# A change to a kernel

A Trainium2 kernel in raw Bass. Each change is traced through the code before it is run; then its result is given, and at the end why.

## The inputs

From the reference program:

~~~python
D_MODEL = 1024
BATCH = 1
SEQ = 256
DEPTH = 1
CONV_DIM = 512
CONV_WIDTH = 31
GLA_HEADS = 4
GLA_DK = 128
GLA_DV = 256
GLA_LOWRANK = 16
GLA_TAU = 16.0
GLA_CHUNK = 64
QK_DIM = GLA_HEADS * GLA_DK
V_DIM = GLA_HEADS * GLA_DV
N_BRANCH = 2
N_GROUPS = 4
EXPERTS_PER_GROUP = 8
N_EXPERTS = N_GROUPS * EXPERTS_PER_GROUP
TOP_K = 2
D_EXPERT = 512
EPS = 1e-6
N_MOD = 6
IN_SIZES = (2 * CONV_DIM, QK_DIM, QK_DIM, V_DIM, V_DIM, GLA_LOWRANK, N_BRANCH * D_MODEL)
IN_DIM = 2 * CONV_DIM + 2 * QK_DIM + 2 * V_DIM + GLA_LOWRANK + N_BRANCH * D_MODEL
ATTN_GROUPS = ((128, 1), (512, 4), (2048, 16))
N_ATTN_GROUPS = len(ATTN_GROUPS)
HEADS_PER_GROUP = 6
ATTN_HEADS = N_ATTN_GROUPS * HEADS_PER_GROUP
HEAD_DIM = 64
ATTN_WIDTH = ATTN_HEADS * HEAD_DIM
ATTN_OUT_WIDTH = HEADS_PER_GROUP * HEAD_DIM
REL_BUCKETS = 32
REL_MAX_DISTANCE = 2048
POOL_WINDOWS = (2, 4, 8, 16)
POOL_WIDTH = D_MODEL
POOL_GROUP = POOL_WIDTH // len(POOL_WINDOWS)
SSD_INNER = D_MODEL
SSD_HEAD_DIM = 64
def setup_inputs(seed=0):
    out = dict(first_inputs(seed))
    for name, value in second_inputs(seed + 1).items():
        if name != "x":
            out[name + "_2"] = value
    return out
def setup_inputs(seed=0):
    import zlib
    import numpy as np
    out = dict(_drawn_inputs(seed))
    spreads = {}
    factors = {'g_norm1': 3.339,
     'b_dw': 8.0,
     'g_conv_ln': 6.402,
     'b_conv_ln': 8.0,
     'b_conv_pw': 8.0,
     'b_a2': 8.0,
     'g_gla_norm': 6.684,
     'g_norm2': 2.878,
     'b_router_g': 8.0,
     'b_router_e': 8.0,
     'rel_bias_2': 7.733,
     'ln1_g_2': 3.582,
     'b_gate_2': 8.0,
     'ssd_conv_b_2': 4.74,
     'ssd_norm_w_2': 6.52,
     'ln2_g_2': 4.694,
     'ffn_conv_b_2': 4.837,
     'final_g_2': 25.873,
     'ssd_d_2': 49.206}
    for name, (base, spread) in spreads.items():
        noise = np.random.default_rng([zlib.crc32(name.encode()), seed]).standard_normal(out[name].shape)
        drawn = base * np.exp(spread * noise) if base else spread * noise
        out[name] = __import__('jax').numpy.asarray(drawn.astype(out[name].dtype))
    for name, factor in factors.items():
        out[name] = (out[name] * factor).astype(out[name].dtype)
    return out
~~~

## The kernel

This version passes the check below. Parts that the changes do not touch are left out, as marked.

~~~python
from contextlib import ExitStack
import concourse.bass as bass
from concourse import mybir
import numpy as np
F32 = mybir.dt.float32
F32R = mybir.dt.float32r
U32 = mybir.dt.uint32
ALU = mybir.AluOpType
ACT = mybir.ActivationFunctionType
AX = mybir.AxisListType.X
P = 128
S = 256
# ... lines 13 to 15 left out
NS = 3
SLOT = 2048
NU = 4
UNIT = 1024
WIDE = 4096
# ... lines 21 to 30 left out
CONSTS = [("ident", 128), ("ones", 128), ("sel", 6), ("u128", 128), ("before", 128), ("invcnt", 4 * 256), ("iota", 64), ("down4", 4)]
CONSTS1 = [("u64", 128), ("masks", 7 * 128), ("oh", 3 * 384)]
CAP = 32
def spans(table):
    at, out = 0, {}
# ... lines 36 to 45 left out
def constants():
    c = np.zeros((P, NCONST), np.float32)
    def put(name, v):
        at, n = CONST_AT[name]
        c[:v.shape[0], at:at + n] = v
    i = np.arange(P)
    put("ident", np.eye(P))
    put("ones", np.ones((P, P)))
    le = i[:, None] <= i[None, :]
    same = i[:, None] // 64 == i[None, :] // 64
    put("u64", (le & same) / 16.0)
    put("u128", le * 1.0)
# ... lines 58 to 62 left out
    put("masks", np.concatenate(ms, 1) * 1.0)
    t = np.arange(S) + 1
    put("invcnt", np.broadcast_to(np.concatenate([1.0 / np.minimum(t, w) for w in WINDOWS]), (P, 4 * S)))
    dist = 255 - np.arange(384)
    nf = np.maximum(dist, 1).astype(np.float32)
    large = 16 + (np.log(nf / np.float32(16)) / np.float32(np.log(2048 / 16)) * np.float32(16)).astype(np.int32)
    bucket = np.where(dist < 16, np.maximum(dist, 0), np.minimum(large, 31))
    oh = np.zeros((33, 3, 384))
    for g, (w, dil) in enumerate(((128, 1), (512, 4), (2048, 16))):
        ok = (dist >= 0) & (dist <= w) & (dist % dil == 0)
        oh[bucket[ok], g, np.arange(384)[ok]] = 1.0
        oh[32, g, ~ok] = -1e30
# ... lines 75 to 81 stand in the diff
    def __init__(self, name):
        self.name, self.sem, self.at, self.count = name, None, {}, 0
    def up(self, label=None, by=1):
        self.count += by
        self.at[label] = self.count
        return self.sem, by
    def __getitem__(self, label):
        return self.sem, self.at.get(label, 1)
    def now(self):
        return self.sem, self.count
class Blank:
    def skip(self, *a, **k):
# ... lines 94 to 105 left out
def build(nc, T, out, scratch):
    ctx = ExitStack()
    with ctx:
# ... lines 109 to 112 left out
        ARENA = 40870
        FINE = 12288
        arena = ctx.enter_context(nc.sbuf_tensor("arena", [P, ARENA], F32))
        with nc.sbuf_tensor("fine1", [P, FINE], F32R) as fine1:
            pass
        with nc.sbuf_tensor("above", [P, FINE], F32) as above:
            pass
        fine2 = ctx.enter_context(nc.sbuf_tensor("fine2", [P, FINE], F32R))
        idxb = ctx.enter_context(nc.sbuf_tensor("idxb", [P, 17], U32))
# ... lines 122 to 125 left out
        def flat(v):
            names = "abcd"[:len(v.shape) - 1]
            return v.rearrange(f"p {' '.join(names)} -> p ({' '.join(names)})")
        top = [0]
        def buf(n, *shape, at=None):
            if at is None:
                at = top[0]
                top[0] += n
            assert at + n <= ARENA, (at, n)
            v = arena[:, at:at + n]
            return shaped(v, *shape) if shape else v
# ... lines 137 to 140 left out
        ring = [buf(SLOT) for _ in range(NS)]
        xbase = top[0]
# ... lines 143 to 155 left out
        aacc_at = top[0]
        aacc = buf(1024, 2, 512)
        base = top[0]
        sq = shaped(flat(xT), 8, 256)
        consts1_at = top[0]
# ... lines 161 to 163 left out
        q_at = top[0]
# ... lines 165 to 170 left out
        early_at = ARENA - 3 * WIDE
        assert top[0] <= early_at
        St = buf(3072, 3, 4, 256, at=early_at)
        qb = buf(1024, 4, 256, at=early_at + 3072)
        top[0] = early_at + WIDE
# ... lines 176 to 180 left out
        attn = buf(1024, 2, 4, 128, at=xbase)
        kdT = buf(1024, 2, 4, 128, at=xbase + 1024)
        a1 = tmpm[:, 0:256]
        oh = shaped(flat(u)[:, 0:1152], 3, 384)
        rep = shaped(scr[:, 0:1152], 3, 384)
        lgT = shaped(scr[:, 2048:3072], 2, 512)
        lx = shaped(scr[:, 3072:4096], 2, 512)
        *es, eb, qe, ke = (scr[:, 1024 * i:1024 * i + 1024] for i in range(5))
        qf, kf, bf = flat(q), flat(kk), flat(bcs)
        dec = small[:, 0:16]
        dec3 = shaped(dec, 4, 4)
        ss = small[:, 16:24]
        rs = small[:, 24:32]
        on = shaped(scr[:, 1024:3072], 2, 1024)
        junk = tmpm[:, 256:512]
        mu = tmpm[:, 0:256]
# ... lines 197 to 203 stand in the diff
            return consts[:, at:at + n] if at < NCONST0 else consts1[:, at - NCONST0:at - NCONST0 + n]
        ident, ones, u128, before = (const(n) for n in ("ident", "ones", "u128", "before"))
        invcnt = shaped(const("invcnt"), 4, 256)
        iota = const("iota")
        down4 = const("down4")
        sel = const("sel")
        eps = col("eps")
        u64 = const("u64")
        masks = shaped(const("masks"), 7, 128).bitcast(U32)
        rtab, wa2 = col("rtab", 0, 18), col("w_a2", 0, 512)
        wr = shaped(col("w_r", 0, 288), 8, 36)
        wa1 = shaped(col("w_a1", 0, 128), 8, 16)
        wdt = shaped(col("w_dt", 0, 128), 8, 16)
        top[0] = base
        lgc = buf(256)
        rt = shaped(buf(256), 2, P)
        gm, wg, mx, oh4, t4, ex, sel8, m8, oi, o1, o2, om, ws, tmp = (rt[:, :, a:a + n] for a, n in (
            (0, 1), (1, 1), (2, 1), (4, 4), (8, 4), (12, 4), (16, 8), (24, 8), (32, 2), (40, 8), (48, 8), (56, 8), (64, 8), (72, 32)))
        comb = buf(64, 2, 32)
        mask = buf(64, 2, 32)
        rank = buf(64, 2, 32)
# ... lines 225 to 246 stand in the diff
        merged = u
        dtx = buf(32)
        dtt = buf(192)
        dx, dl, da, dcs, dd = (dtt[:, 32 * i:32 * i + 32] for i in range(5))
        an = dtt[:, 160:176]
        gate_b = [buf(2048, 8, 256) for _ in range(2)]
        zs = buf(2048, 8, 256)
        p0 = buf(8 * 264, 8, 264)
        base2 = top[0]
        q2 = buf(2304, 9, 256)
        k2 = buf(2304, 9, 256)
# ... lines 258 to 266 left out
        top[0] = base2
        over = top[0]
        top[0] = over + 768
        p1, p2 = (buf(8 * 264, 8, 264) for _ in range(2))
        pd = buf(2048, 8, 256)
        py = shaped(flat(p0)[:, 0:2048], 8, 256)
        xb = buf(12 * 259, 12, 259)
        xc = buf(3072, 12, 256)
        top[0] = over
# ... lines 276 to 279 left out
        ys = shaped(flat(xb)[:, 0:2048], 8, 256)
# ... lines 281 to 283 left out
        assert top[0] <= over + 768 + 2 * 2112 + 2048
        top[0] = base2
# ... lines 286 to 292 left out
        pieces, at_piece, loads, load_at = [], {}, [], {}
        def add_load(name, src, kt, n):
            slot = len(loads) % NS
            load_at[name] = len(loads)
# ... lines 297 to 313 left out
        add_pieces("w_out", T["w_out"][0], 0, 1024)
        LOADS1, PIECES1 = len(loads), len(pieces)
# ... lines 316 to 334 left out
        w_down = [add_load(("down", i), down[256 * i:256 * i + 256, :].rearrange("(t p) n -> p t n", p=P), 2, 1024)
                  for i in range(11)]
        fines = (fine1, fine2)
        x_hi = [shaped(f[:, 0:2048], 8, 256) for f in fines]
        x_lo = [shaped(f[:, 2048:4096], 8, 256) for f in fines]
        w_parts = [[[f[:, 4096 + UNIT * (2 * i + j):4096 + UNIT * (2 * i + j) + UNIT] for j in range(2)] for i in range(NU)]
                   for f in fines]
        FACTOR = dict(q="u1", k="u1", gt="u1", a="u1", r="u1", v="u1", gates="u1", gla_o="og", w_out="merged1",
                      q2="u2", k2="u2", v2="u2", pool="u2", z="u2", gate0="u2", xbc="u2", gate1="u2", gate2="u2",
                      w_b="py", w_c="ys", w_o="merged2", up="u3")
        FIRST = dict(u1="q", og="gla_o", merged1="w_out", u2="q2", py="w_b", ys="w_c", merged2="w_o", u3="up")
        BEFORE = dict(og=("gates", 7), merged1=("gla_o", 3), py=("gate2", 3), ys=("w_b", 3), merged2=("w_c", 3), u3=("w_o", 3))
# ... lines 347 to 358 stand in the diff
            n = 12 * quad + i
            return n % NW, wides[n % NW].rearrange("p (e t n) -> p e t n", e=2, t=4 if i < 8 else 2), n
        def general_of(e0, i):
            n = 96 + 3 * e0 + i
            kt, cs = ((8, 512), (8, 512), (4, 1024))[i]
            at = GENERAL[n % NG]
            return at, shaped(wides[at], kt, cs), n
        x_in, consts_in, cols_in, consts1_in, oh_in = (signal(n) for n in ("x_in", "consts_in", "cols_in", "consts1_in", "oh_in"))
        consts_late, cols_late = signal("consts_late"), signal("cols_late")
        row_out, rep_out, toep_in, final_in = (signal(n) for n in ("bias_row_out", "bias_rows_out", "toep_in", "final_row_in"))
        out_written = [signal(f"out_written{i}") for i in range(4)]
        ada_in = [signal(f"ada_in{i}") for i in range(9)]
        ring_in = [signal(f"ring_in{i}") for i in range(NS)]
        wide_in = [signal(f"wide_in{i}") for i in range(NW)]
        general_in = [signal(f"general_in{i}") for i in range(NW)]
        h_in, ada_row_v, normed, scaled_v, x_lo_v, w_lo_v, out_v = (signal(n) for n in (
            "h_in", "ada_rows_by_vector", "normed", "scaled_by_vector", "x_lo", "w_lo_by_vector", "pieces_out_by_vector"))
        mod_out, logit, cum, decay_v, masked, states_out, conv, lnorm_v, o_norm, og_out = (signal(n) for n in (
            "mod_out", "decay_logits", "cumulated", "decay_by_vector", "masked", "states_out", "conv_taps",
            "layer_norm_by_vector", "o_normed", "o_gated"))
        route, gathered, hid_v, expert_v, general_v, moe_h = (signal(n) for n in (
# ... lines 380 to 387 left out
        rep_on, softplus, decay_a, kd_out, lnorm_a, o_sq, o_norm_a, act_on = (signal(n) for n in (
# ... lines 389 to 396 left out
        x_turned, norm_sum, ada_sum, ada_mod, rep_made, products_of, small_made, scores, kd_turned, states, ln_sum, o_made, on_turned, conv_out = (
            signal(n) for n in ("x_turned", "norm_sum", "ada_sum", "ada_mod", "bias_rows_made", "products", "decay_in", "scores", "kd_turned",
# ... lines 399 to 410 left out
        def lo_done(n, half):
            return w_lo_v[n, half]
        def out_of(name):
            return out_v if name in ON_VECTOR else out_a
        def ada_slot(f):
# ... lines 416 to 421 left out
            return (f - 24) % 3, ada_slots2[(f - 24) % 3], f - 3 if f >= 27 else None
# ... lines 423 to 438 left out
        def tensor_program(e):
# ... lines 440 to 460 left out
            def make_first(p, half, bank):
                name, ph = FACTOR[p.name], int(p.n >= PIECES1)
# ... lines 463 to 472 left out
                if half:
                    for kt in range(KT):
                        e.wait_ge(*x_lo_v[name, "tile", kt])
# ... lines 476 to 478 left out
            def make(half_at):
                p, half = pieces[half_at // 2], half_at % 2
                ph = int(p.n >= PIECES1)
# ... lines 482 to 493 left out
                if first:
                    e.wait_ge(*x_lo_v[FACTOR[p.name], half])
# ... lines 496 to 508 left out
            def advance(name, n):
                for _ in range(n):
                    assert pieces[state["split"] // 2].name == name, (pieces[state["split"] // 2].name, name)
# ... lines 512 to 543 left out
            def norm(i, squares=sq):
# ... lines 545 to 551 left out
                ins.then_inc(*norm_sum.up(i))
# ... lines 553 to 616 left out
            for li in range(7):
# ... lines 618 to 635 left out
                if li == 4:
                    ada_sums(10)
                    bank = misc(route, "bias")
# ... lines 639 to 685 left out
            e.wait_ge(*conv["taps"])
# ... lines 687 to 705 left out
            e.wait_ge(*act_on["conv"])
            for m0 in range(0, 8, 2):
                bank = misc(out_v, ("pw", m0))
                if m0 % 4 == 0:
                    e.wait_ge(*ring_in[load_at["pw", m0 // 4] % NS]["pw", m0 // 4])
# ... lines 711 to 716 left out
            bank = misc(route, "bias row")
            e.wait_ge(*route["bias"])
# ... lines 719 to 727 left out
            advance("w_out", 2)
            ada_sums(15)
            advance("w_out", 2)
            flush()
            bank = misc(rstd_a, 1)
            raw = misc(route, "columns")
            def raw_logits(pair):
                e.wait_ge(*out_v["w_out", pair])
# ... lines 736 to 745 left out
            e.wait_ge(*route["wr"])
# ... lines 747 to 751 left out
            sum_squares(6, False).then_inc(*norm_sum.up(1))
# ... lines 753 to 763 left out
            bank = take(1, route, "count")
            spin(4, bank)
            e.wait_ge(*route["mask"])
            e.wait_ge(*consts_late[0])
            e.matmul(bank[:, 0:64], before, flat(mask), start=True, stop=False, skip_group_check=True)
            e.matmul(bank[:, 32:64], ones, mask[:, 0, :], start=False, stop=True, skip_group_check=True).then_inc(*router.up("ranks"))
            def gather_tokens(quad, gs=(0, 1)):
                for g in gs:
                    bank = take(2 + g, gathered, (quad, g))
                    for j in range(4):
                        k = 4 * g + j
                        for tc in range(2):
                            ins = e.matmul(bank[:, j * P:j * P + P], uT[:, tc, k * P:k * P + P],
# ... lines 777 to 779 left out
            e.wait_ge(*route["hot", 0])
# ... lines 781 to 783 left out
            for quad in range(8):
                i = quad % 2
                if quad == 4:
                    e.wait_ge(*route["flag"])
                    reg = e.alloc_register()
                    e.reg_load(reg, idxb[0:1, 16:17])
# ... lines 790 to 809 left out
                if quad == 0:
                    ada_to_mod(2, bank=4)
                    e.wait_ge(*route["hot"])
# ... lines 813 to 823 left out
                ob = [take(2 + n, (expert_a, expert_v)[n], ("ye", quad)) for n in range(2)]
                e.wait_ge(*hidT_out[quad])
                if quad == 7:
                    for k in range(4):
                        s, _, n = wide_of(quad, 8 + k)
                        slot = shaped(wides[s], 4, 1024)
# ... lines 830 to 850 left out
                for m in range(8):
                    if quad == 0 and m % 2 == 0:
                        take(4 + m // 2, moe_h, m + 1)
                    if m == 0:
                        e.wait_ge(*expert_a["ye", quad])
                    if m == 4:
                        e.wait_ge(*expert_v["ye", quad])
                    if quad == m == 0:
                        e.wait_ge(*mod_out[2])
                    ins = e.matmul(banks[4 + m // 2][:, (m % 2) * 256:(m % 2) * 256 + 256], ye[:, i, m * P:m * P + P],
                                   sendT[:, i, :], start=quad == 0 and m % 2 == 0, stop=quad == 7, skip_group_check=True)
                    if quad == 7 and m % 2 and m < 7:
                        ins.then_inc(*sent.up(("end", m)))
                ins.then_inc(*sent.up(quad))
            with e.If_ne(reg, 0):
                for tc in range(2):
                    ins = as_row(banks[0][:, 256 + tc * P:256 + tc * P + P], tc)
                ins.then_inc(*general_t.up("row"))
                e.wait_ge(*route["combO"])
                for tc in range(2):
                    ins = e.transpose(banks[0][0:32, tc * P:tc * P + P], combO[:, tc, :], ident)
                ins.then_inc(*general_t.up("combT"))
                e.wait_ge(*general_v["combT"])
                for e0 in range(0, NE, 2):
                    bank = banks[1 + e0 // 2 % 3]
                    if e0 >= 6:
                        e.wait_ge(*general_v["combB", e0 - 6])
                    for j in range(2):
                        ins = e.matmul(bank[:, j * 256:j * 256 + 256], ident[0:32, e0 + j:e0 + j + 1].to_broadcast([32, P]),
                                       combT[0:32, :], start=True, stop=True)
                    ins.then_inc(*general_t.up(("combB", e0)))
                e.wait_ge(*general_v["combB", NE - 2])
                e.wait_ge(*general_v["u"])
                for x in range(NE):
# ... lines 885 to 889 left out
                    for g in range(2):
                        for wn in range(2):
                            bank = banks[2 * g + wn]
                            if x:
                                e.wait_ge(*(general_a["silu", x - 1, g] if wn == 0 else general_v["mul", x - 1, g]))
# ... lines 895 to 902 left out
                    e.wait_ge(*general_v["hid", x, 1])
# ... lines 904 to 909 left out
                e.wait_ge(*general_v["hid", NE - 1, 1])
# ... lines 911 to 922 left out
            e.wait_ge(*ring_in[load_at["v8"] % NS]["v8"])
# ... lines 924 to 1008 left out
            for m0 in range(0, 8, 2):
                bank = misc(out_v, ("w_a", m0))
                if m0 % 4 == 0:
                    e.wait_ge(*ring_in[load_at["w_a", m0 // 4] % NS]["w_a", m0 // 4])
# ... lines 1013 to 1018 left out
            e.wait_ge(*ring_in[load_at["pool_w"] % NS]["pool_w"])
# ... lines 1020 to 1151 left out
        def vector_program(e):
# ... lines 1153 to 1155 left out
            def ts(o, a, s_1, f1, s_2=None, f2=None):
                if f2 is None:
                    return e.tensor_scalar(o, a, s_1, None, f1)
                return e.tensor_scalar(o, a, s_1, s_2, f1, f2)
# ... lines 1160 to 1178 left out
            def move_out(p):
# ... lines 1180 to 1186 left out
                elif p.name == "gla_o":
# ... lines 1188 to 1194 left out
                elif p.name == "w_out":
# ... lines 1196 to 1200 left out
                elif p.name == "k2":
# ... lines 1202 to 1204 left out
                elif p.name == "w_b":
# ... lines 1206 to 1208 left out
                elif p.name == "w_c":
# ... lines 1210 to 1212 left out
                elif p.name == "w_o":
# ... lines 1214 to 1216 left out
                elif p.name == "up":
# ... lines 1218 to 1221 left out
                    for j, m in enumerate(ms):
                        ins = ts(cv[i][:, j, :], pads[i][:, j, 0:256], col("ffn_conv_w_2", 3 * m), ALU.mult, col("ffn_conv_b_2", m),
# ... lines 1224 to 1240 left out
            def low_half():
                at = state["split"]
                p, half = pieces[at // 2], at % 2
                hi, lo = (x[:, 0:4 * p.width] for x in w_parts[int(p.n >= PIECES1)][at % NU])
                e.wait_ge(*w_hi_a[p.n, half])
                tt(lo, flat(p.slot[:, 4 * half:4 * half + 4, :]), hi.bitcast(F32), ALU.subtract).then_inc(*w_lo_v.up((p.n, half)))
                state["split"] += 1
                flush(NU - 1)
            def advance(name, n):
                for _ in range(2 * n):
                    assert pieces[state["split"] // 2].name == name, (pieces[state["split"] // 2].name, name)
# ... lines 1252 to 1256 left out
            def x_low(name, src, g):
                at = slice(4 * g, 4 * g + 4)
                ph = int(at_piece[FIRST[name], 0] >= PIECES1)
                e.wait_ge(*x_hi_a[name, g])
                tt(x_lo[ph][:, at, :], src[:, at, :], x_hi[ph][:, at, :].bitcast(F32), ALU.subtract).then_inc(*x_lo_v.up((name, g)))
# ... lines 1262 to 1281 left out
            def norm_split(i, name, g_col):
                ph = int(at_piece[FIRST[name], 0] >= PIECES1)
                for k in range(KT):
# ... lines 1285 to 1287 left out
                    ins.then_inc(*x_lo_v.up((name, "tile", k)))
# ... lines 1289 to 1298 left out
            def scale(k):
                if k % 4 == 0:
                    e.wait_ge(*normed[0, k // 4])
                ts(u[:, k, :], sq[:, k, :], am[:, k:k + 1], ALU.mult, mod[:, k:k + 1], ALU.add).then_inc(*scaled_v.up((0, k)))
            def rest(k):
                e.wait_ge(*scaled_v[0, k])
                e.wait_ge(*x_hi_a["u1", "tile", k])
                tt(x_lo[0][:, k, :], u[:, k, :], x_hi[0][:, k, :].bitcast(F32), ALU.subtract).then_inc(*x_lo_v.up(("u1", "tile", k)))
# ... lines 1307 to 1357 left out
            def factors(li):
# ... lines 1359 to 1361 left out
                late, early = (slice(m, 2 * m), slice(0, m)) if li else (slice(0, 2 * m), slice(0, 2 * m))
# ... lines 1363 to 1368 left out
                tt(ko[:, :, early], kt[:, :, early], et[:, :, early], ALU.mult).then_inc(*decay_v.up(("k", li)))
            def conv_taps():
                e.wait_ge(*out_v["a", 1])
                e.wait_ge(*fills["zp"])
                for m in range(4):
                    ts(cacc[:, m, :], zp[:, m, 0:256], col("w_dw", m * 31), ALU.mult, col("b_dw", m), ALU.add).then_inc(
                        *conv.up((m, 0)))
                yield
                for j in range(1, 31):
                    for m in range(4):
                        e.wait_ge(*conv[m, j - 1])
                        stt(cacc[:, m, :], zp[:, m, j:j + 256], col("w_dw", m * 31 + j), cacc[:, m, :], ALU.mult, ALU.add).then_inc(
                            *conv.up((m, j) if j < 30 or m < 3 else "taps"))
# ... lines 1382 to 1385 left out
            for li in range(7):
# ... lines 1387 to 1407 left out
                if li == STATES_AT:
# ... lines 1409 to 1412 left out
                    tt(flat(qb), qf, eb, ALU.mult).then_inc(*decay_v.up("qb"))
# ... lines 1414 to 1432 left out
                if li == 4:
                    e.wait_ge(*router["bias"])
                    rb = col("router_b")[0:36, :]
                    tt(rb, bank_of(route, "bias")[0:36, 0:1], rb, ALU.add).then_inc(*route.up("bias"))
                    tt(wr, wr, spread(am[:, 8:16], 36), ALU.mult).then_inc(*route.up("wr"))
# ... lines 1438 to 1440 left out
            ts(mu, bank_of(lnorm_v, "mu")[:, 0:256], 1.0 / 512, ALU.mult).then_inc(*lnorm_v.up("mu"))
# ... lines 1442 to 1447 left out
            for tc in range(2):
                for j in range(2):
                    ins = ts(on[:, tc, j * 256:j * 256 + 256], bank_of(o_norm, (tc, 0))[:, j * 256:j * 256 + 256],
# ... lines 1451 to 1456 left out
            for tc in range(2):
                for g in range(2):
                    e.wait_ge(*on_turned[tc, g])
                    e.wait_ge(*act_on["r", g])
# ... lines 1461 to 1465 left out
            e.wait_ge(*act_on["gates", 1])
            for m0 in range(0, 8, 2):
# ... lines 1468 to 1475 left out
                elif m0 < 6:
                    x_low("og", r, m0 // 2 - 1)
            e.wait_ge(*act_on["gates", 3])
            e.wait_ge(*out_v["pw", 6])
            e.wait_ge(*router["bias row"])
            e.tensor_copy(bias_row, bank_of(route, "bias row")[:, 0:36]).then_inc(*route.up("bias row"))
            advance("gla_o", 3)
            advance("w_out", 1)
# ... lines 1484 to 1486 left out
            advance("w_out", 3)
            flush()
            e.wait_ge(*out_v["w_out", 3])
# ... lines 1490 to 1492 left out
            def step(ins, label=None):
                ins.then_inc(*route.up(label))
                e.wait_ge(*route.now())
# ... lines 1496 to 1506 left out
            e.wait_ge(*route["bias row"])
            raw = bank_of(route, "columns")
            logits = shaped(lgc[:, 0:72], 2, 36)
            stt(logits[:, 0, :], raw[:, 0:36], rstd_of[:, 0:1], bias_row, ALU.mult, ALU.add).then_inc(*route.up())
            step(stt(logits[:, 1, :], raw[:, 36:72], rstd_of[:, 1:2], bias_row, ALU.mult, ALU.add), "columns")
            l4, le = logits[:, :, 0:4], logits[:, :, 4:36]
            step(e.reduce_max(gm[:, :, 0], l4, AX))
            tt(ex, l4, over(gm, 4), ALU.subtract).then_inc(*route.up("ex"))
            step(tt(oh4, l4, over(gm, 4), ALU.is_equal))
            step(tt(t4, oh4, repeat(down4, 2), ALU.mult))
            step(e.reduce_max(mx[:, :, 0], t4, AX))
            step(tt(oh4, t4, over(mx, 4), ALU.is_equal))
            step(tt(groups(tmp), groups(le), over(oh4, 4, 8), ALU.mult), "logits")
            step(e.reduce_sum(sel8, tmp.rearrange("p t (g e) -> p t e g", g=4), AX))
            e.max(m8[:, 0, :], sel8[:, 0, :]).then_inc(*route.up())
            step(e.max(m8[:, 1, :], sel8[:, 1, :]))
            for tc in range(2):
                ins = e.max_index(idxb[:, 8 * tc:8 * tc + 8], m8[:, tc, :], sel8[:, tc, :]).then_inc(*route.up("best"))
            tt(ws[:, :, 0:1], m8[:, :, 1:2], m8[:, :, 0:1], ALU.subtract).then_inc(*route.up("gap"))
            e.wait_ge(*route["best"])
            step(e.tensor_copy(oi, shaped(idxb[:, 0:16], 2, 8)[:, :, 0:2]))
            tt(o1, repeat(iota[:, 0:8], 2), over(oi[:, :, 0:1], 8), ALU.is_equal).then_inc(*route.up())
            step(tt(o2, repeat(iota[:, 0:8], 2), over(oi[:, :, 1:2], 8), ALU.is_equal))
            step(tt(om, o1, o2, ALU.add))
            tt(groups(mask), over(oh4, 4, 8), under(om, 4), ALU.mult).then_inc(*route.up("mask"))
            e.wait_ge(*router["ranks"])
            e.wait_ge(*route["mask"])
            ranks = bank_of(route, "count")
            step(stt(slotn, shaped(ranks[:, 0:64], 2, 32), 1.0, mask, ALU.add, ALU.mult))
            def hot_of(e0, n):
                at = iota[:, 1:CAP + 1].rearrange("p (o x c) -> p o x c", o=1, x=1).to_broadcast([P, 2, n, CAP])
                return tt(hot[:, :, e0:e0 + n, :], over(slotn[:, :, e0:e0 + n], n, CAP), at, ALU.is_equal)
            hot_of(0, 4).then_inc(*route.up(("hot", 0)))
            def gather_tokens(quad):
                i = quad % 2
                for g in range(2):
# ... lines 1543 to 1545 left out
                    for j in range(4):
                        k = 4 * g + j
                        ts(xg[:, i, k, :], bank_of(gathered, (quad, g))[:, j * P:j * P + P], perm[:, 0, k:k + 1], ALU.mult,
# ... lines 1549 to 1551 left out
            hot_of(4, 28).then_inc(*route.up("hot"))
            e.wait_ge(*route_a["ex"])
            e.reciprocal(wg, wg).then_inc(*route.up())
            e.wait_ge(*route_a["gap"])
            step(ts(ws[:, :, 2:3], ws[:, :, 1:2], 1.0, ALU.add))
            step(e.reciprocal(ws[:, :, 3:4], ws[:, :, 2:3]))
            step(tt(ws[:, :, 4:5], ws[:, :, 3:4], wg, ALU.mult))
            tt(o1, o1, over(ws[:, :, 4:5], 8), ALU.mult).then_inc(*route.up())
            step(tt(ws[:, :, 5:6], ws[:, :, 4:5], ws[:, :, 1:2], ALU.mult))
            step(tt(o2, o2, over(ws[:, :, 5:6], 8), ALU.mult))
            step(tt(o1, o1, o2, ALU.add))
            step(tt(groups(comb), over(oh4, 4, 8), under(o1, 4), ALU.mult), "comb")
# ... lines 1564 to 1571 stand in the diff
                if quad == 4:
                    e.wait_ge(*route["flag"])
                    reg = e.alloc_register()
                    e.reg_load(reg, idxb[0:1, 16:17])
                e.wait_ge(*silu_a[quad])
                e.wait_ge(*up_made[quad, 7])
                if quad:
                    e.wait_ge(*hid_turned[quad - 1])
                tt(hid.rearrange("p (t a) -> p a t", t=4), shaped(s1, P, 4), shaped(banks[1][:, :], P, 4), ALU.mult).then_inc(
                    *hid_v.up(quad))
                if quad == 0:
                    mod_of(2)
# ... lines 1584 to 1588 left out
                tt(sendw[:, i, :, :].rearrange("p t (e c) -> p t e c", e=4), hot[:, :, 4 * quad:4 * quad + 4, :],
                   comb[:, :, 4 * quad:4 * quad + 4].rearrange("p t (e o) -> p t e o", o=1).to_broadcast([P, 2, 4, CAP]),
# ... lines 1591 to 1594 left out
                e.tensor_copy(ye[:, i, 512:1024], banks[3][:, :]).then_inc(*expert_v.up(("ye", quad)))
            with e.If_ne(reg, 0):
                e.wait_ge(*sent[7])
                e.wait_ge(*general_t["row"])
                for g in range(2):
                    tt(u[:, 4 * g:4 * g + 4, :], repeat(banks[0][:, 256:512], 4), h[:, 4 * g:4 * g + 4, :], ALU.mult).then_inc(
                        *general_v.up(("u", g)))
                for k in range(KT):
                    e.wait_ge(*general_v["u", k // 4])
                    ts(u[:, k, :], u[:, k, :], am[:, 8 + k:9 + k], ALU.mult, mod[:, 24 + k:25 + k], ALU.add).then_inc(*general_v.up("u"))
                e.wait_ge(*general_t["combT"])
                e.tensor_copy(combT[0:32, :], banks[0][0:32, 0:256]).then_inc(*general_v.up("combT"))
                for e0 in range(0, NE, 2):
                    e.wait_ge(*general_t["combB", e0])
                    e.tensor_copy(combB[:, e0:e0 + 2, :], shaped(banks[1 + e0 // 2 % 3][:, :], 2, 256)).then_inc(
                        *general_v.up(("combB", e0)))
                e.wait_ge(*general_v["combB", NE - 2])
                for x in range(NE):
                    hb = x % 2
                    for g in range(2):
# ... lines 1615 to 1619 left out
                        tt(hv, shaped(sG[:, g, :], 2, 256), shaped(banks[2 * g + 1][:, :], 2, 256), ALU.mult).then_inc(
                            *general_v.up(("mul", x, g)))
                        e.wait_ge(*general_v["mul", x, g])
                        tt(hv, hv, combB[:, x:x + 1, :].to_broadcast([P, 2, 256]), ALU.mult).then_inc(*general_v.up(("hid", x, g)))
                e.wait_ge(*general_t["down", NE - 1])
                e.wait_ge(*general_v["hid", NE - 1, 1])
# ... lines 1626 to 1632 left out
            for k in range(KT):
                if k % 4 == 0:
                    e.wait_ge(*normed[2, k // 4])
                ts(h[:, k, :], sq[:, k, :], am[:, 16 + k:17 + k], ALU.mult, mod[:, 48 + k:49 + k], ALU.add).then_inc(*scaled_v.up((2, k)))
# ... lines 1637 to 1641 left out
            for k in range(KT):
                ts(u[:, k, :], sq[:, k, :], col("ln1_g_2", k), ALU.mult).then_inc(*scaled_v.up((3, k)))
# ... lines 1644 to 1649 left out
            def soften(n):
# ... lines 1651 to 1666 left out
                ts(mx, mx, -1.0, ALU.mult).then_inc(*soft_v.up(("max", n)))
# ... lines 1668 to 1747 left out
            for b in range(3):
                for m in range(4 * b, 4 * b + 4):
                    ts(xc[:, m, :], xb[:, m, 0:256], col("ssd_conv_w_2", 4 * m), ALU.mult, col("ssd_conv_b_2", m), ALU.add).then_inc(
# ... lines 1751 to 1770 left out
            def decayed(n):
# ... lines 1772 to 1785 left out
                for j in range(4):
                    ins = ts(Lb[:, j * P:j * P + P], bank[:, j * P:j * P + P],
# ... lines 1788 to 1822 left out
            e.wait_ge(*act_on["z", 1])
# ... lines 1824 to 1891 left out
        def scalar_program(e):
# ... lines 1893 to 1895 left out
            def move_out(p):
# ... lines 1897 to 1900 left out
                for j, ps in enumerate(one):
# ... lines 1902 to 1904 left out
                    elif p.name == "k":
                        ins = act(kk[:, m, :], ps, ACT.Copy)
                    elif p.name == "gt":
                        ins = act(sig[:, m, :], ps, ACT.Sigmoid)
                    elif p.name == "r":
                        ins = act(r[:, m, :], ps, ACT.Copy)
                    elif p.name == "gates":
                        ins = act(gates[:, m, :], ps, ACT.Copy)
                    elif p.name == "q2":
                        ins = act(q2[:, m, :], ps, ACT.Copy, scale=0.125)
                    elif p.name == "pool":
                        ins = act(p0[:, m, 8:264], ps, ACT.Copy)
                    elif p.name == "z":
                        ins = act(zs[:, m, :], ps, ACT.Copy)
                    elif p.name in ("gate0", "gate1", "gate2"):
                        i = int(p.name[4])
                        ins = act(gate_b[i % 2][:, m, :], ps, ACT.Identity, bias=col("b_gate_2", 8 * i + m))
                    elif p.name == "xbc":
# ... lines 1923 to 1925 left out
                elif p.name == "v2":
                    ins = act(vT[:, :, c:c + 256], both, ACT.Copy)
                elif p.name == "up":
# ... lines 1929 to 1942 left out
            def high_half():
                at = state["split"]
                p, half = pieces[at // 2], at % 2
                if half == 0:
                    e.wait_ge(*ring_in[load_at[p.name, p.i] % NS][p.name, p.i])
                if NU <= at < 2 * PIECES1 or at >= 2 * PIECES1 + NU:
                    e.wait_ge(*products_of[(at - NU) // 2, at % 2])
                elif at >= 2 * PIECES1:
                    e.wait_ge(*sent[7])
                hi = w_parts[int(p.n >= PIECES1)][at % NU][0][:, 0:4 * p.width]
                act(hi, flat(p.slot[:, 4 * half:4 * half + 4, :]), ACT.Copy).then_inc(*w_hi_a.up((p.n, half)))
                state["split"] += 1
                flush(NU - 1)
            def advance(name, n):
                for _ in range(2 * n):
                    assert pieces[state["split"] // 2].name == name, (pieces[state["split"] // 2].name, name)
# ... lines 1959 to 1963 left out
            def x_high(name, src, g):
# ... lines 1965 to 1968 left out
                act(x_hi[int(at_piece[FIRST[name], 0] >= PIECES1)][:, at, :], src[:, at, :], ACT.Copy).then_inc(*x_hi_a.up((name, g)))
# ... lines 1970 to 1974 left out
            def root(i):
                e.wait_ge(*norm_sum[i])
                act(rstd_of, bank_of(rstd_a, i)[:, 0:2], ACT.Sqrt, bias=eps, scale=1.0 / D).then_inc(*rstd_a.up(i))
            def norm_split(i, name, scale_col, shift_col=None):
                hi = x_hi[int(at_piece[FIRST[name], 0] >= PIECES1)]
# ... lines 1980 to 2080 left out
            ins.then_inc(*act_on.up("conv"))
            e.wait_ge(*out_a["r", 3])
            for g in range(2):
                act(r[:, 4 * g:4 * g + 4, :], r[:, 4 * g:4 * g + 4, :], ACT.Silu).then_inc(*act_on.up(("r", g)))
            flush()
            e.wait_ge(*out_a["gates", 7])
            for g in range(4):
                act(gates[:, 4 * g:4 * g + 4, :], gates[:, 4 * g:4 * g + 4, :], ACT.Sigmoid).then_inc(*act_on.up(("gates", g)))
            advance("gla_o", 1)
            for g in range(2):
                e.wait_ge(*og_out[1, g])
                x_high("og", r, g)
# ... lines 2093 to 2095 left out
            advance("w_out", 1)
# ... lines 2097 to 2099 left out
            advance("w_out", 1)
            advance("w_out", 2)
            flush()
            rows_ada(2)
            norm_rows(1, lambda pair: out_v["w_out", pair])
            e.wait_ge(*normed[1, "r"])
            for tc in range(2):
                for g in range(2):
                    e.wait_ge(*u_turned[tc, g])
                    act(shaped(uT[:, tc, :], 8, P)[:, :, 64 * g:64 * g + 64],
                        bank_of(uT_out, (tc, g))[:, :].rearrange("p (a t) -> p t a", t=8), ACT.Copy,
                        scale=rstd_of[:, tc:tc + 1]).then_inc(*uT_out.up((tc, g)))
            e.wait_ge(*route["ex"])
# ... lines 2113 to 2115 left out
            e.wait_ge(*route["gap"])
            act(ws[:, :, 1:2], ws[:, :, 0:1], ACT.Exp).then_inc(*route_a.up("gap"))
            for quad in range(8):
                i = quad % 2
                if quad == 4:
                    e.wait_ge(*route["flag"])
                    reg = e.alloc_register()
                    e.reg_load(reg, idxb[0:1, 16:17])
# ... lines 2124 to 2134 left out
                act(ye[:, i, 0:512], banks[2][:, :], ACT.Copy).then_inc(*expert_a.up(("ye", quad)))
            with e.If_ne(reg, 0):
                e.wait_ge(*sent[7])
                for x in range(NE):
                    for g in range(2):
                        e.wait_ge(*general_t["up", x, g, 0])
                        if x:
                            e.wait_ge(*general_v["mul", x - 1, g])
                        act(sG[:, g, :], banks[2 * g][:, :], ACT.Silu).then_inc(*general_a.up(("silu", x, g)))
                e.wait_ge(*general_t["down", NE - 1])
                e.wait_ge(*general_v["hid", NE - 1, 1])
# ... lines 2146 to 2207 left out
            for g in range(2):
                act(zs[:, 4 * g:4 * g + 4, :], zs[:, 4 * g:4 * g + 4, :], ACT.Silu).then_inc(*act_on.up(("z", g)))
# ... lines 2210 to 2273 left out
            def down_high(n):
                if n % 2 == 0:
                    e.wait_ge(*ring_in[load_at["down", n // 2] % NS]["down", n // 2])
# ... lines 2277 to 2307 left out
        def gpsimd_program(e):
            e.memset(cz[:, :, :], 0.0).then_inc(*fills.up("cz"))
            e.memset(a1[0:17, :], 1.0).then_inc(*fills.up("a1"))
            e.memset(zp[:, :, 0:30], 0.0).then_inc(*fills.up("zp"))
            e.wait_ge(*row_out[0])
            e.wait_ge(*scores[2, 1])
            e.dma_start(bass.AP(scratch.tensor, 0, [[rows, P], [1, rows]]),
                        bass.AP(scratch.tensor, P * rows, [[0, P], [1, rows]])).then_inc(*rep_out.up(0, 16))
            e.wait_ge(*moe_h[7])
            e.memset(p0[:, :, 0:8], 0.0).then_inc(*fills.up("p0"))
            e.wait_ge(*yaF_out[1])
            e.memset(p1[:, :, 0:8], 0.0)
            e.memset(p2[:, :, 0:8], 0.0).then_inc(*fills.up("p12"))
            e.memset(xb[:, :, 0:3], 0.0).then_inc(*fills.up("xb"))
            e.wait_ge(*out_v["w_c", 3])
# ... lines 2323 to 2335 stand in the diff
            def load(name, n=1):
                for i in range(n):
                    label = (name, first[name]) if name in first else name
                    at = load_at[label]
                    prior = at - NS
                    if prior >= 0 and not LOADS1 <= at < LOADS1 + NS:
                        kind = names[prior]
                        if kind in at_piece:
                            e.wait_ge(*lo_done(at_piece[kind], 1))
                        elif kind[0] == "down":
                            e.wait_ge(*down_v["w", 2 * kind[1] + 1])
                        else:
                            e.wait_ge(*fp32_done(kind))
                    elif prior >= 0:
                        e.wait_ge(*sent[7])
                    slot, src = loads[at]
                    e.dma_start(slot, src).then_inc(*ring_in[at % NS].up(label, 16))
                    if name in first:
                        first[name] += 1
            names = list(load_at)
# ... lines 2356 to 2359 left out
                if kind == "pool_w":
                    return branch_out["pool", 3]
                if kind[0] == "pw":
                    return conv_out[4 * kind[1] + 2]
                return branch_out["w_a", 4 * kind[1] + 2]
            def expert(quad, i):
                s, slot, n = wide_of(quad, i)
                if n >= NW:
                    prior, pi = (n - NW) // 12, (n - NW) % 12
                    e.wait_ge(*(up_made[prior, pi | 1] if pi < 8 else down_made[prior, pi - 8 | 1]))
                elif n < len(early):
                    e.wait_ge(*on_turned[1, 1])
# ... lines 2372 to 2382 stand in the diff
                    return
                src, at, kt = (w1v, 4 * (i // 2), 4) if i < 4 else (w3v, 4 * (i // 2) - 8, 4) if i < 8 else (w2v, 2 * (i // 2) - 8, 2)
                for x in range(2):
                    e.dma_start(slot[:, x, :, :], src[quad, :, 2 * (i % 2) + x, at:at + kt, :]).then_inc(*wide_in[s].up(n, 16))
            e.dma_start(xT, T["x"].rearrange("o (t p) d -> p (o t) d", p=P)).then_inc(*x_in.up(0, 16))
            e.dma_start(consts[:, 0:CONSTS_FIRST], T["consts"][:, 0:CONSTS_FIRST]).then_inc(*consts_in.up("first", 16))
            e.dma_start(cols[:, 0:COLS_FIRST], T["cols"][:, 0:COLS_FIRST]).then_inc(*cols_in.up("first", 16))
            for j in range(4):
                ada(j)
                if j == 1:
                    e.dma_start(flat(oh)[0:33, :], T["consts"][0:33, NCONST0 + NCONST1:NCONST]).then_inc(*oh_in.up(0, 16))
            load("q", 2)
# ... lines 2395 to 2398 left out
            ada(4)
            e.dma_start(consts[:, CONSTS_FIRST:NCONST0], T["consts"][:, CONSTS_FIRST:NCONST0]).then_inc(*consts_late.up(0, 16))
            load("gt", 1)
            ada(5)
            load("gt", 1)
            ada(6)
            load("a", 2)
            ada(7)
            load("r", 3)
            ada(8)
            load("r", 1)
            load("v", 2)
            ada(9)
            load("v", 2)
            load("gates", 2)
            ada(10)
# ... lines 2415 to 2422 stand in the diff
            expert(0, 1)
            ada(13)
            load("gla_o", 2)
            ada(14)
            load("w_out", 3)
# ... lines 2428 to 2433 stand in the diff
                    reg = e.alloc_register()
                    e.reg_load(reg, idxb[0:1, 16:17])
                for i in range(0 if quad else len(early), 12):
                    expert(quad, i)
            with e.If_ne(reg, 0):
                e.wait_ge(*sent[7])
                for x in range(NE):
                    for i, name in enumerate(("w1", "w3", "w2")):
                        s, slot, n = general_of(x, i)
                        if n - 96 >= NG:
                            px, pi = (n - NG - 96) // 3, (n - NG - 96) % 3
                            e.wait_ge(*(general_t["up", px, 1, pi] if pi < 2 else general_t["down", px]))
                        e.dma_start(slot, T[name][0, x].rearrange("(t p) n -> p t n", p=P)).then_inc(*general_in[s].up(n, 16))
                for s in GENERAL:
# ... lines 2448 to 2490 left out
DIRECT = ["x", "w_ada", "w_in", "w_conv_pw", "w_gla_o", "w_out", "w1", "w3", "w2", "w_ada_f", "w_in_2", "w_a_2", "pool_w_2", "w_b_2", "w_c_2", "w_o_2",
          "ffn_w_up_2", "ffn_w_down_2"]
def lay_columns(inputs):
# ... lines 2494 to 2497 left out
    def pad(v):
        return np.concatenate([v, np.zeros((P - v.shape[0], v.shape[1]), np.float32)])
    def tiles(v):
        return v.reshape(-1, P, v.shape[1]).transpose(1, 0, 2).reshape(P, -1)
    def rows(v):
        return np.broadcast_to(v.reshape(1, -1), (P, v.size))
    a = {k: np.asarray(v) for k, v in inputs.items()}
    parts = {
        "w_dw": taps(a["w_dw"][0]), "ssd_conv_w_2": taps(a["ssd_conv_w_2"][0]),
        "ffn_conv_w_2": taps(a["ffn_conv_w_2"][0]),
        "ssd_d_2": fcol(np.repeat(a["ssd_d_2"][0], 64)),
        "router_b": pad(np.concatenate([a["b_router_g"][0], a["b_router_e"][0]]).reshape(-1, 1)),
        "dt_bias": rows(a["ssd_dt_bias_2"][0]), "a_log": rows(a["ssd_a_log_2"][0]),
        "eps": np.full((P, 1), 1e-6, np.float32),
        "rtab": pad(np.concatenate([a["rel_bias_2"], np.ones((1, 18), np.float32)])),
        "w_a2": pad(np.concatenate([a["w_a2"][0], a["b_a2"]])),
        "w_a1": tiles(a["w_in"][0][:, IN1["a1"]:IN1["a1"] + 16]),
        "w_dt": tiles(a["w_in_2"][0][:, IN2["dt"]:IN2["dt"] + 16]),
        "w_r": tiles(np.concatenate([a["w_router_g"][0], a["w_router_e"][0]], 1)),
    }
    out = []
    for name, n in COLS:
        v = parts[name] if name in parts else fcol(a[name])
        assert v.shape == (P, n), (name, v.shape)
        out.append(v)
    return np.ascontiguousarray(np.concatenate(out, 1).astype(np.float32, copy=False))
def kernel(**inputs):
# ... lines 2525 to 2527 left out
    arrays = {n: np.ascontiguousarray(np.asarray(inputs[n])) for n in DIRECT}
    arrays["cols"] = lay_columns(inputs)
    arrays["consts"] = constants()
    arrays["final_row"] = np.ascontiguousarray(np.broadcast_to(np.asarray(inputs["final_g_2"]).reshape(1, D), (P, D)))
# ... lines 2532 to 2540 left out
~~~

## The check

Each version is built for the chip and then run in the instruction-level simulator with its race detector on. The run must end, and the outputs must be finite and agree with the reference within bounds. A version can fail by a data race, a semaphore race, a deadlock, NaN or inf, wrong values, a read of memory that it has not written, or a refusal by the build. The simulator fills memory that was never written with NaN and refuses most reads of bytes that still belong to an earlier tile. The race detector takes semaphore waits and drains, with what follows from them, as order. Queue order serves between TensorE's matmuls and transposes, except in the row-tile case below; on another engine it does not order a compute instruction's write after an earlier compute instruction's read, whatever the distance. It also counts as data races, when nothing orders them, two engines on one PSUM bank and 32-partition quadrant, reads included; two matmuls from different row tiles of one tiling mode into one bank and quadrant; and two Pool instructions in which different Q7 cores both read or both write the same 16 partitions, the cores being counted from each operand's start partition. A wait on an engine's compute instruction covers its earlier compute instructions. Most reads of SBUF or PSUM bytes last written under another tensor's name are refused, padding included.

## Change 1, to the kernel above

~~~diff
--- before.py
+++ after.py
@@ -75,7 +75,7 @@
     put("oh", oh.reshape(33, -1))
     put("before", (i[:, None] < i[None, :]) * 1.0)
     put("sel", (i[:, None] % 32 == np.arange(6)[None, :]) * 1.0)
-    put("iota", np.broadcast_to(np.arange(64), (P, 64)))
+    put("iota", np.broadcast_to(np.where(np.arange(64) < 9, np.arange(64), -7), (P, 64)))
     put("down4", np.broadcast_to(4 - np.arange(4), (P, 4)))
     return c
 class Signal:
@@ -197,7 +197,7 @@
         ada_slots = [flat(gates)[:, 0:SLOT], flat(gates)[:, SLOT:2 * SLOT], flat(St)[:, 0:SLOT], arena[:, q_at:q_at + SLOT],
                      flat(v), scr[:, 0:SLOT], scr[:, SLOT:2 * SLOT], arena[:, q_at - SLOT:q_at],
                      arena[:, early_at + SLOT:early_at + 2 * SLOT]]
-        ada_slots2 = [arena[:, q_at:q_at + SLOT], flat(v), arena[:, consts1_at:consts1_at + SLOT]]
+        ada_slots2 = [arena[:, xbase:xbase + SLOT], arena[:, consts1_at:consts1_at + SLOT], flat(u)]
         assert NCONST1 + 1024 >= SLOT
         def const(name):
             at, n = CONST_AT[name]
@@ -225,22 +225,24 @@
         slotn = buf(64, 2, 32)
         combO = buf(64, 2, 32)
         cnt = buf(2)
-        uT_at = top[0]
-        uT = buf(2048, 2, 1024)
+        uT_at = 0
+        uT = buf(2048, 2, 1024, at=uT_at)
         hot = buf(2 * 32 * CAP, 2, 32, CAP)
         hot2 = hot.rearrange("p t e c -> p t (e c)")
+        assert top[0] <= q_at
+        top[0] = q_at + WIDE
         sendw = buf(512, 2, 2, 128)
         sendT = buf(512, 2, 256)
         xg = buf(2048, 2, 8, 128)
         s1 = buf(512)
         hid = buf(512)
         hidT = buf(1024, 2, 4, 128, at=aacc_at)
-        ye = buf(2048, 2, 1024)
+        ye = buf(2048, 2, 1024, at=xbase)
         moe_end = top[0]
         assert moe_end <= early_at
         combT = buf(256, at=xbase + 1024)
-        combB = buf(8192, 32, 256, at=uT_at + 2048)
-        assert uT_at + 2048 + 8192 <= moe_end
+        combB = buf(8192, 32, 256, at=q_at)
+        assert q_at + 8192 <= moe_end
         hidG = buf(2048, 2, 4, 256, at=uT_at)
         sG = buf(1024, 2, 512, at=xbase)
         top[0] = base
@@ -347,12 +349,10 @@
         ROWS = ("v", "v2")
         TILE_BY_TILE = ("u1", "u2", "u3")
         ON_VECTOR = ("a", "gla_o", "w_out", "k2", "w_b", "w_c", "w_o")
-        early = [arena[:, at:at + WIDE] for at in (early_at + WIDE, early_at + 2 * WIDE, early_at)]
-        wides = early + [arena[:, 0:WIDE]] + [above[:, WIDE * i:WIDE * i + WIDE] for i in range(FINE // WIDE)] + [
-            arena[:, WIDE:2 * WIDE]]
-        assert 2 * WIDE == xbase + 2048
+        early = [arena[:, at:at + WIDE] for at in (early_at + WIDE, early_at + 2 * WIDE, early_at, q_at)]
+        wides = early + [arena[:, SLOT:SLOT + WIDE]] + [above[:, WIDE * i:WIDE * i + WIDE] for i in range(FINE // WIDE)]
         NW = len(wides)
-        GENERAL = list(range(NW - 1))
+        GENERAL = [i for i in range(NW) if i != 3]
         NG = len(GENERAL)
         w1v, w3v, w2v = (T[n][0].rearrange("(j e) (p t) n -> j p e t n", e=4, p=P) for n in ("w1", "w3", "w2"))
         def wide_of(quad, i):
@@ -1564,8 +1564,8 @@
             step(e.tensor_copy(rank, shaped(ranks[:, 0:64], 2, 32)))
             e.wait_ge(*router["count"])
             step(e.reduce_max(cnt[:, 0:1], ranks[:, 64:96], AX), "count")
-            ts(idxb[:, 16:17], cnt[:, 0:1], CAP + 0.5, ALU.is_gt).then_inc(*route.up("flag"))
-            step(ts(combO, rank, CAP - 0.5, ALU.is_gt))
+            ts(idxb[:, 16:17], cnt[:, 0:1], 8.5, ALU.is_gt).then_inc(*route.up("flag"))
+            step(ts(combO, rank, 7.5, ALU.is_gt))
             step(tt(combO, combO, comb, ALU.mult), "combO")
             for quad in range(8):
                 i = quad % 2
@@ -2323,13 +2323,15 @@
             for i in range(NP_):
                 e.memset(pads[i][:, :, 0:2], 0.0).then_inc(*fills.up(("ffn", i)))
         def sync_program(e):
-            def ada(j):
-                for f in (2 * j, 2 * j + 1):
+            def ada(j, halves=(0, 1)):
+                for f in (2 * j + i for i in halves):
                     s, mem, prior = ada_slot(f)
                     if prior is not None:
                         e.wait_ge(*ada_sum[prior])
+                    elif f == 25:
+                        e.wait_ge(*act_on["conv"])
                     elif f == 26:
-                        e.wait_ge(*act_on["conv"])
+                        e.wait_ge(*x_lo_v["og", 1])
                     elif f >= 24:
                         e.wait_ge(*o_made[1, 1])
                     e.dma_start(shaped(mem, 4, 512), ada_source(f)).then_inc(*ada_in[s].up(f, 16))
@@ -2372,11 +2374,10 @@
                     if n == 1:
                         e.wait_ge(*lnorm_v["scaled"])
                 elif n == len(early):
-                    e.wait_ge(*w_lo_v[PIECES1 - 1, 1])
-                elif n < NW - 1:
+                    assert load_at["w_out", 3] % NS == 0
+                    e.wait_ge(*w_lo_v[PIECES1 - 2, 1])
+                else:
                     e.wait_ge(*products_of[PIECES1 - 1, 1])
-                else:
-                    e.wait_ge(*norm_sum[1])
                 if quad == 7 and i >= 8:
                     for x in range(4):
                         e.dma_start(shaped(wides[s], 4, 1024)[:, x, :], w2v[quad, :, x, i - 8, :]).then_inc(*wide_in[s].up(n, 16))
@@ -2415,8 +2416,9 @@
             load("gates", 2)
             ada(11)
             load("gates", 4)
-            ada(12)
+            ada(12, (0,))
             load("pw", 2)
+            ada(12, (1,))
             load("gla_o", 1)
             expert(0, 0)
             load("gla_o", 1)
@@ -2428,6 +2430,7 @@
             ada(15)
             load("w_out", 1)
             expert(0, 2)
+            expert(0, 3)
             for quad in range(8):
                 if quad == 4:
                     e.wait_ge(*route["flag"])
~~~

### Trace

1. The diff, hunk by hunk.
 - `iota`: entries 9 to 63 become -7; 0 to 8 keep their values.
 - `ada_slots2`: the three late ada slots move from `q_at`, `v`, consts1 to `xbase`, consts1, `u`.
 - MoE buffers: `uT` goes to arena 0; `sendw`, `sendT`, `xg`, `s1`, `hid` follow `q_at + WIDE`; `ye` goes to `xbase`; `combB` goes to `q_at`; `hidG` follows `uT_at`, hence 0.
 - `early` gains `q_at` as wide 3; wide 4 is `arena[SLOT:SLOT + WIDE]`; wides 5 to 7 are in `above`; `GENERAL` skips wide 3.
 - Thresholds: flag at 8.5, `combO` at 7.5.
 - `ada`: takes halves; f 25 waits on conv, f 26 on `x_lo_v["og", 1]`.
 - `expert`: n = 4 waits on `w_lo_v[PIECES1 - 2, 1]`, n = 5 to 7 on the last product.
 - Sync order: ada 12 is split around `load("pw", 2)`; `expert(0, 3)` is added.

2. Does the shortened iota break routing? `o1` and `o2` use `iota[:, 0:8]`, values 0 to 7, unchanged. `hot_of` uses entries 1 to 32, now 1..8 and then -7. `slotn = (rank + 1) * mask` is never negative, so -7 never matches. Ranks 0 to 7 get slots 1 to 8; rank 8 gives 9, which matches nothing.

3. Are tokens of rank 8 and above lost or doubled? `combO` keeps `rank > 7.5`, that is rank 8 up, times `comb`. The hot path covers exactly ranks 0 to 7. The flag is count > 8.5, so 9 or more tokens. With 512 assignments over 32 experts the mean is 16, so some count exceeds 8 and `If_ne(reg, 0)` is always entered. The two paths partition the assignments; the general path now really runs, and its layout matters.

4. Addresses. The old assert `2 * WIDE == xbase + 2048` gives xbase = 6144, and the three ring slots take 0..6144. `uT` and `hidG` are 0..2048 (slot 0). Wide 4 is 2048..6144 (slots 1 and 2). `ye` is 6144..8192; `sG` is 6144..7168; `combT` is 7168..7424. These are disjoint except `ye` against `sG` and `combT`, and `uT` against `hidG`. Above `q_at + 4096`: 512 + 512 + 2048 + 512 + 512 = 4096, so `moe_end` = `q_at` + 8192 and the `combB` assert holds with equality. `hot` stays below `q_at` by its assert.

5. Can `uT` be written while ring slot 0 is still read? The new assert puts `("w_out", 3)` in slot 0. `uT` is written by ScalarE after `u_turned`, which follows `norm_rows(1, ...)` on `out_v["w_out", pair]`. The w_out products need both the high and low halves of the last piece, so the slot's readers have completed. Closed.

6. Can wide 4 be overwritten too early? Pieces w_out 1 and 2 lie in slots 1 and 2. `low_half` waits on `w_hi_a[p.n, half]` before its own read, and `w_lo_v[PIECES1 - 2, 1]` covers VectorE's earlier instructions. ScalarE's high half of piece 2 implies the earlier ones by the covering rule. The upper part of old wide 7, which needed `norm_sum[1]` because it covered xbase..8192, is no longer a weight slot. The wides in `above` overlie `fine1`, whose readers end at `products_of[PIECES1 - 1, 1]`. Closed.

7. Does `expert(0, 3)` land on live data at `q_at`? It waits on `on_turned[1, 1]`. The old code placed ada data at `q_at` and in `v` after `o_made[1, 1]`, so those bytes were free then. The buffer lines 165 to 170 are left out; what else falls in the 4096 words is not visible. The late ada slots no longer use `q_at` or `v`, so no ada DMA competes.

8. Late ada slots. f = 24, 27, 30 use xbase; 25, 28, 31 consts1; 26, 29 `u`. The first waits on `o_made[1, 1]`: `attn` and `kdT` are at xbase, and TensorE has finished reading them. Later ones wait on `ada_sum[f - 3]`. Is f = 30 still wanted when the norm-1 squares fill `sq` at xbase? TensorE runs `ada_sums(15)` before the last two w_out advances; ScalarE runs `rows_ada(2)` before `norm_rows(1, ...)`, on the other side of the sums. Consts1 still waits on `act_on["conv"]`, as f = 26 did there.

9. Is `u` free for f = 26? `x_lo_v["og", 1]` follows the high half of og, and `BEFORE["og"]` is gates 7, the last user of the u1 factor. The phase-1 merge destination is in left-out lines (1188 to 1200, 1468 to 1475); `merged = u` is an alias defined among the second stage's buffers. No printed line shows phase 1 writing it during the ada use.

10. Can the new ada waits close a cycle? f = 26 needs og's low half, which needs the pw loads and `advance("gla_o", 1)`. Both pw loads and two gla_o loads are issued before `ada(13)`, and the rest of gla_o after it, so og does not need a load queued behind it. f = 25 waits on conv with the pw loads ahead of it; conv itself needs no load queued behind it. The calls of `ada_sums` for 12 to 14 are in left-out lines; if TensorE asked for f = 25 before the layer-norm sums there would be a cycle, but nothing printed shows it.

11. `ye` at xbase: the first write follows quad 0's down matmuls, issued after `norm_sum.up(1)`. The Trainium skill's TensorE page says matmuls start and complete in program order, so the reads of `sq` and of ada slot 0 are over. Closed.

12. Wide rotation. NW = 4 + 1 + 3 = 8, as before. In quad 0, n = 0 to 3 are issued early and the loop starts at 4, so each is loaded once. n = 8 waits on the prior user of n = 0, and so on to n = 95. NG = 7: `general_of` reuses wides 0, 1, 2, 4, 5, 6, 7, the first seven after `sent[7]` and the next after `general_t` of the load seven earlier. Wide 3 is left alone because `combB` covers it.

13. The general path over the new layout. VectorE waits on `sent[7]` before writing `combT`, `combB` and `hidG`. `sent[7]` follows every gather from `uT`, every weight read at `q_at` and every `ye` and `sendT` read. ScalarE also waits on `sent[7]` before `sG`. `comb` and `combO` lie below `q_at`, so `combB` does not erase them. `hidG` (0..2048) does not meet wide 4, which starts at 2048.

14. Afterwards, ring slot 0 is reloaded for stage two while `hidG` was read last by the down matmuls of expert NE-1. The sync exit loop `for s in GENERAL:` has its body left out. Old wide 3 was arena 0..4096 and needed its own last reader finished before the same ring loads. The final load's reader is `general_t["down", NE - 1]`, which is also the last reader of `hidG`; a wait on that covers both. The `p0` memset waits on `moe_h[7]`.

15. Weighing. The forced capacity of 8 is consistent in iota, flag and `combO`, and the general path has ordered, disjoint buffers. The riskiest new access is `hidG` in ring slot 0, closed at entry by `sent[7]`, its exit resting on unseen lines; next is f = 26 into `u`, guarded by `x_lo_v["og", 1]`. A deadlock over the late ada waits is the main residual risk. No fault follows from the printed lines, so the forecast is a pass.

Verdict before the run: it passes the check (chance of passing: 75 in 100).

### Result

The version failed with a data race.

~~~text
PsumBankConflict: PSUM bank conflict (core 0): DVE READ(bank0) and the earlier PE WRITE(bank0) both use PSUM bank 0, partitions 0-31, and nothing orders them: the earlier instruction is PE instruction #2986 and engine DVE is only synchronized with PE instructions through #2984.
Prior Instruction I-8608 :  PE Matmult out=[dt.float32@bank0_set+128:[[512, 32], [1, 128]]] in=[dt.float32@arena_set+8192:[[40870, 128], [1, 128]], dt.float32@arena_set+17528:[[40870, 128], [1, 32]]] start_tensor_calc=True stop_tensor_calc=True is_transpose=True tile_size=(128, 32) tile_position=(0, 0)  update:S[general_products]++1
Current Instruction I-3309 : DVE TensorTensor wait:S[general_products]>=1 out=[dt.float32@arena_set+13514:[[40870, 128], [1, 1024]]] in=[dt.float32@bank0_set+256:[[512, 128], [0, 4], [1, 256]], dt.float32@arena_set+11466:[[40870, 128], [1, 1024]]] op=AluOpType.mult  update:S[general_by_vector]++1
~~~

## Trying a fix

PE #2986 is the second combT transpose: it writes bank 0 from column 128, partitions 0-31, and raises `general_products`. The DVE instruction is the g = 0 multiply that reads columns 256 to 511 of the same bank; its wait for `general_products` >= 1 covers `general_t["row"]`, PE #2984, only. After "row", TensorE waits for `route["combO"]`, which says nothing of the `u` multiplies, and writes bank 0 while VectorE may be reading it; disjoint columns do not help. The slip stands in the unchanged general path. The thresholds 8.5 and 7.5 set it off: 512 assignments over 32 experts put some count at 16 or more, so the branch is entered. TensorE must wait for the second multiply before transposing. The other printed bank handovers in this branch already wait for their readers.

~~~diff
--- before.py
+++ after.py
@@ -868,4 +868,5 @@
                 ins.then_inc(*general_t.up("row"))
                 e.wait_ge(*route["combO"])
+                e.wait_ge(*general_v["u", 1])
                 for tc in range(2):
                     ins = e.transpose(banks[0][0:32, tc * P:tc * P + P], combO[:, tc, :], ident)
~~~

`general_v["u", 1]` is raised by the second multiply, and VectorE's wait covers the first, so both reads of bank 0 end before either transpose starts. The multiplies need only `sent[7]` and "row", both raised before the new wait, so no cycle forms, and no count changes. The remaining risk is a second fault in the branch that now runs: left-out waits around `hidG`, or the exit loop over `GENERAL` before ring slot 0 is reloaded. A pass is more likely than not. Chance of passing: 72 in 100.

The patched version passed the check.

The pass confirms that ordering the transposes after both multiplies cures the fault and that no second one stopped the run; the patched version was not run on a chip. "VectorE's wait covers the first" is false: the wait is TensorE's. Of the two thresholds, only the flag's 8.5 makes the branch taken; 7.5 only selects the assignments kept in `combO`. The patch gives up the overlap of the multiplies with the transposes. Transposing `combO` into `banks[3]`, with VectorE's copy moved along, is another place to mend, untested.

## Why change 1 failed

The rule comes from the check and the Trainium skill's PSUM page: two engines on one bank and 32-partition quadrant need an order between them, whatever the columns. The same lines stand in the starting kernel, inside `e.If_ne(reg, 0)`. They were likely protected there by the flag threshold `CAP + 0.5`, 32.5, staying unmet.

A chip would be harmed whenever the accesses overlap: the page gives `PSUM_COLLISION`, status 1004 and wrong data for readers (not run here).

The trace in hindsight. Step 13 stopped short: it took up the general path only as an SBUF layout question. Step 15 went wrong: it called the path's buffers "ordered, disjoint", which does not hold for the order on bank 0, and its "No fault follows from the printed lines" is false, since the bank 0 accesses of both engines and their waits are printed. No step followed PSUM bank 0, though step 3 had found that the path "now really runs". That finding made the whole branch new code to trace.

The wait that stood before the transposes, `e.wait_ge(*route["combO"])`, could be seen to be too early: its increment comes from the router code, before any read of the row. The `general_v["combT"]` wait comes after the transposes and cannot hold them back.

The deadlock over late ada waits, ranked in step 15 as the main residual risk, is not what the check met. The patched version keeps those waits and ends. The average of 16 in step 3 recounts correctly, and the addresses in step 4 agree with the printed sizes.

To carry over. When a change to a threshold makes a rarely taken branch certain, trace that branch like new code. For each PSUM bank and quadrant, check that waits, or what follows from them, order the accesses of any two engines, reads included, even where the columns differ. Here that meant TensorE's next write after VectorE's last read.
